# A change to a kernel

A Trainium2 kernel in raw Bass. Each change is traced through the code before it is run; then its result is given, and at the end why.

## The inputs

From the reference program:

~~~python
D_MODEL = 1024
BATCH = 1
SEQ = 512
DEPTH = 4
N_MIXERS = 3
N_HEADS = 16
HEAD_DIM = 64
Q_DIM = N_HEADS * HEAD_DIM
N_KV_HEADS = 4
GQA_GROUP = N_HEADS // N_KV_HEADS
WINDOW = 128
BLOCK = 128
GMLP_WIDTH = D_MODEL
GMLP_CHUNK = 128
GMLP_GROUPS = 8
GMLP_GROUP_DIM = GMLP_WIDTH // GMLP_GROUPS
KV_RANK = 128
IDX_HEADS = 8
IDX_DIM = 64
TOPK_MAX = 256
REL_BUCKETS = 32
REL_MAX_DIST = 128
D_FF = 2816
CONV_WIDTH = 3
EPS = 1e-6
SWA_IN = (N_HEADS + 2 * N_KV_HEADS) * HEAD_DIM
DSA_SPLITS = (Q_DIM, Q_DIM + KV_RANK, Q_DIM + KV_RANK + IDX_HEADS * IDX_DIM, Q_DIM + KV_RANK + IDX_HEADS * IDX_DIM + IDX_DIM)
DSA_IN = DSA_SPLITS[3] + IDX_HEADS
kernel_name = 'hybrid_swa_gmlp_dsa_convffn'
~~~

The reference program's inputs, by name, type and shape:

~~~text
x: float32 [1, 512, 1024]
rel_bias: float32 [32, 16]
l0_norm_pre_mix: float32 [1024]
l0_norm_post_mix: float32 [1024]
l0_attn_w_in: float32 [1024, 1536]
l0_attn_sinks: float32 [16]
l0_attn_w_out: float32 [1024, 1024]
l0_norm_pre_ffn: float32 [1024]
l0_norm_post_ffn: float32 [1024]
l0_ffn_w_up: float32 [1024, 5632]
l0_ffn_conv_w: float32 [3, 5632]
l0_ffn_conv_b: float32 [5632]
l0_ffn_w_down: float32 [2816, 1024]
l1_norm_pre_mix: float32 [1024]
l1_norm_post_mix: float32 [1024]
l1_gmlp_w_in: float32 [1024, 2048]
l1_gmlp_ln_g: float32 [1024]
l1_gmlp_ln_b: float32 [1024]
l1_gmlp_w_s: float32 [8, 128, 128]
l1_gmlp_b_s: float32 [8, 128]
l1_gmlp_w_out: float32 [1024, 1024]
l1_norm_pre_ffn: float32 [1024]
l1_norm_post_ffn: float32 [1024]
l1_ffn_w_up: float32 [1024, 5632]
l1_ffn_conv_w: float32 [3, 5632]
l1_ffn_conv_b: float32 [5632]
l1_ffn_w_down: float32 [2816, 1024]
l2_norm_pre_mix: float32 [1024]
l2_norm_post_mix: float32 [1024]
l2_dsa_w_in: float32 [1024, 1736]
l2_dsa_kv_norm: float32 [128]
l2_dsa_kidx_norm: float32 [64]
l2_dsa_w_uk: float32 [128, 16, 64]
l2_dsa_w_uv: float32 [128, 16, 64]
l2_dsa_w_out: float32 [1024, 1024]
l2_norm_pre_ffn: float32 [1024]
l2_norm_post_ffn: float32 [1024]
l2_ffn_w_up: float32 [1024, 5632]
l2_ffn_conv_w: float32 [3, 5632]
l2_ffn_conv_b: float32 [5632]
l2_ffn_w_down: float32 [2816, 1024]
l3_norm_pre_mix: float32 [1024]
l3_norm_post_mix: float32 [1024]
l3_attn_w_in: float32 [1024, 1536]
l3_attn_sinks: float32 [16]
l3_attn_w_out: float32 [1024, 1024]
l3_norm_pre_ffn: float32 [1024]
l3_norm_post_ffn: float32 [1024]
l3_ffn_w_up: float32 [1024, 5632]
l3_ffn_conv_w: float32 [3, 5632]
l3_ffn_conv_b: float32 [5632]
l3_ffn_w_down: float32 [2816, 1024]
~~~

## The kernel

This version passes the check below. Parts that the changes do not touch are left out, as marked.

~~~python
import math
from contextlib import ExitStack
import numpy as np
import concourse.bass as bass
from concourse import mybir
P = 128
D = 1024
SEQ = 512
DEPTH = 4
KT = D // P
TT = SEQ // P
HEADS = 16
HD = 64
KV_HEADS = 4
PAIRS = HEADS // 2
FF = 2816
FFT = FF // P
# ... lines 18 to 23 left out
EPS = 1e-6
RING = 4
RAW = 4
AHEAD = RING
KINDS = [i % 3 for i in range(DEPTH)]
# ... lines 29 to 34 stand in the diff
BASE = [sum(LAYER_SLABS[:i]) for i in range(DEPTH)]
DOWN = [b + n - DOWN_SLOTS for b, n in zip(BASE, LAYER_SLABS)]
SLABS = sum(LAYER_SLABS)
UNITS = PAIRS * TT
DOUBLES = UNITS // 2
# ... lines 40 to 56 left out
        tables.append(rows)
    return np.concatenate(tables, axis=1)
def build(nc, slabs, x_in, gains, conv, sinks, rel_bias, onehot, wsT, ln_g, ln_b, b_s, kv_g, kidx_g, out):
    f32, f32r, bf16 = mybir.dt.float32, mybir.dt.float32r, mybir.dt.bfloat16
    ALU = mybir.AluOpType
# ... lines 62 to 67 stand in the diff
            return ctx.enter_context(nc.sbuf_tensor(name, shape, dt))
        def sem(name):
            return ctx.enter_context(nc.semaphore(name))
# ... lines 71 to 77 stand in the diff
        act = sb("act", [P, 24, SEQ])
        act_r = nc.alloc_sbuf_tensor_at("act_r", [P, 24, SEQ], f32r, offset=act_at)
        a_hi = sb("a_hi", [P, 2, SEQ], f32r)
        a_lo = sb("a_lo", [P, 2, SEQ], f32r)
        vbuf = sb("vbuf", [P, TT, D])
        work_at = nc.sbuf_base
        work = sb("work", [P, 4, D])
        work_r = nc.alloc_sbuf_tensor_at("work_r", [P, 4, D], f32r, offset=work_at)
        bias_at = nc.sbuf_base
        bias = sb("bias", [P, HEADS, 2 * P])
        bias_r = nc.alloc_sbuf_tensor_at("bias_r", [P, HEADS, 2 * P], f32r, offset=bias_at)
        g_post_at = nc.sbuf_base
        g_post = sb("g_post", [P, D])
        g_post_r = nc.alloc_sbuf_tensor_at("g_post_r", [P, D], f32r, offset=g_post_at)
        g_pre_at = nc.sbuf_base
# ... lines 93 to 98 stand in the diff
        sink_sb = sb("sink_sb", [P, 2, HEADS])
        nsink = sb("nsink", [P, 2, HEADS])
        kv_gain = sb("kv_gain", [P, P])
        kidx_gain = sb("kidx_gain", [P, HD])
        rb_sb = sb("rb_sb", [BUCKETS, HEADS])
        ss = sb("ss", [P, 16])
# ... lines 105 to 116 left out
        ps = ctx.enter_context(nc.psum_tensor("ps", [P, 8, SEQ], f32))
        raw_in = [sem(f"raw_in{r}") for r in range(RAW)]
        hi_made = sem("hi_made")
        lo_made = sem("lo_made")
# ... lines 121 to 123 left out
        w_used = sem("w_used")
        x_loaded = [sem(f"x_loaded{t}") for t in range(TT)]
        consts_in = sem("consts_in")
# ... lines 127 to 147 left out
        xn_made = sem("xn_made")
        xn_T = sem("xn_T")
        h_hi_made = sem("h_hi_made")
        h_made = sem("h_made")
        tap2 = sem("tap2")
        tap1 = sem("tap1")
        tap0 = sem("tap0")
        silu_done = sem("silu_done")
        gated = sem("gated")
        a_hi_made = sem("a_hi_made")
        a_made = sem("a_made")
        s_made = sem("s_made")
# ... lines 160 to 165 stand in the diff
        op_lo = sem("op_lo")
        t1_hi = sem("t1_hi")
        t1_lo = sem("t1_lo")
        s1_hi = sem("s1_hi")
# ... lines 170 to 245 left out
        EXTRA = 3
        AFTER_POOL = {}
        for L in ATT:
            if KINDS[L] == 2:
                AFTER_POOL[BASE[L]] = BASE[L] + 20
        EARLY = 4
        SQUARES = TT + 2 * TT * (2 * DEPTH - 1) + TT - 1
        EARLY_TILES = {}
        for L, (b, kind) in enumerate(zip(BASE, KINDS)):
# ... lines 255 to 259 left out
        flat_bias = bias.rearrange("p h s -> p (h s)")
        flat_vbuf = vbuf.rearrange("p t d -> p (t d)")
        def early_raw(c):
            n = max(b for b in EARLY_TILES if b <= c)
            if n in BASE:
                return act[:, 8 + 2 * (c - n):10 + 2 * (c - n), :].rearrange("p a b -> p (a b)")
            return flat_bias[:, (c - n) * D:(c - n + 1) * D]
        def passed(c):
# ... lines 268 to 279 stand in the diff
            n = DOWN[L] - (DOWN_SLOTS - FFT) * L
            return n + 2 * (c - n - FFT - STEPS) + 1 if c >= n + FFT else c
        def summed(c):
            return any(n <= c < n + FFT for n in DOWN)
# ... lines 284 to 301 left out
        HALF = SEQ // 2
        def quarters(j):
            return [flat_act[:, 2 * SEQ * j + HALF * q:2 * SEQ * j + HALF * (q + 1)] for q in range(4)]
        def s1_place(j):
            return flat_bias[:, 3 * SEQ + HALF * j:3 * SEQ + HALF * (j + 1)] if j < STEPS - 1 else flat_act[:, 0:HALF]
        def pa_place(j):
            return flat_vbuf[:, SEQ * j:SEQ * (j + 1)] if j < 8 else flat_bias[:, SEQ * (j - 8):SEQ * (j - 7)]
# ... lines 309 to 325 left out
        def s1_parts(j):
            if j < S1_AHEAD:
                start = 3 * SEQ + HALF * j
                return work_r[:, 2 + j // 4, HALF * (j % 4):HALF * (j % 4 + 1)], \
                    bias_r.rearrange("p h s -> p (h s)")[:, start:start + HALF]
            q = j - S1_AHEAD
            return h_hi[:, q, 0:HALF], h_lo[:, q, 0:HALF]
        def pa_parts(j):
            r = j % PA_RING
# ... lines 335 to 340 stand in the diff
            return act[:, 17 + 2 * i, :]
        def u3_place(i):
            return act[:, 13 + 2 * i, :]
        def t1_slot(L, j):
            return DOWN[L] + FFT + j
# ... lines 346 to 394 left out
        def sw_scores_of(d):
            bank = 2 * (d % 2)
# ... lines 397 to 407 left out
        def _(sp):
# ... lines 409 to 422 left out
            def ring_slabs(first, end):
                loops = (end - first) // RAW
                with sp.Fori(0, loops) as i:
                    for r in range(RAW):
                        ring(first + r, i)
                for c in range(first + RAW * loops, end):
                    ring(c)
            def early_slabs(n):
                sets = passed(n) - 1
                if sets:
                    sp.wait_ge(early_lo, EARLY * sets)
                if n in BASE:
                    sp.wait_ge(t1_lo, STEPS * BASE.index(n))
                for j in range(EARLY):
                    sp.dma_start(early_raw(n + j), slabs[dram(n + j)]).then_inc(early_in[j], 16)
            for L, kind in enumerate(KINDS):
                n1 = BASE[L] + IN_SLABS[kind] + OUT_SLABS
# ... lines 440 to 444 left out
                else:
                    if L == 0:
                        ring_slabs(EARLY, EARLY + RAW)
                        sp.wait_ge(rows_out, 32)
                        sp.dma_start(bias[:, :, :], bias_dram[0]).then_inc(bias_in, 16)
                        ring_slabs(EARLY + RAW, EARLY + 2 * RAW)
                        sp.dma_start(conv_sb[:, :, :, :], conv).then_inc(consts_in, 16)
                        sp.dma_start(kv_gain[:, :], kv_g.partition_broadcast(P)).then_inc(consts_in, 16)
                        sp.dma_start(kidx_gain[:, :], kidx_g.partition_broadcast(P)).then_inc(consts_in, 16)
                    ring_slabs(BASE[L] + EARLY + (2 * RAW if L == 0 else 0), n1)
                    if kind == 0:
                        sp.wait_ge(sw_added, 2 * DOUBLES * (ATT[L] // 2 + 1))
# ... lines 457 to 463 stand in the diff
                    ring(second_slot(L, j))
            sp.wait_ge(x_new, TT * 2 * DEPTH + 1)
            sp.dma_start(out[0, toks(TT - 1), SEQ:D], x[:, TT - 1, SEQ:D]).then_inc(out_done, 16)
            sp.wait_ge(out_done, 16 * (TT + 1))
        @block.gpsimd
        def _(pool):
# ... lines 470 to 484 left out
            def swa_probs(L):
# ... lines 486 to 491 left out
                def part(d):
# ... lines 493 to 521 left out
            def at_probs(n):
                for d in range(DOUBLES):
                    pool.wait_ge(at_recip, d + 1)
                    for i, b in enumerate(at_tiles(d)):
                        j, probs = 2 * (d % 2) + i, at_scored(d, i)
                        pool.tensor_tensor(probs, probs, rden[:, j, :].unsqueeze(2).to_broadcast([P, 2, (b + 1) * P]),
                                           ALU.mult).then_inc(at_norm, 1)
                    if d in (5, 7):
                        split_lo(n + 16 + d // 2, n + 17 + d // 2)
            def split_lo(n, end):
                pool.wait_ge(lo_made, made(n) - 1)
                for c in range(n, end):
# ... lines 534 to 552 stand in the diff
                    pool.wait_ge(op_lo, STEPS * L + j + 1)
                    pool.dma_start(t1_place(j), even[:, 0:SEQ]).then_inc(t1_first, 16)
                    pool.wait_ge(t1_first, t1_count(L, j))
                    pool.dma_start(t1_place(j), even[:, SEQ:D], accum_op=ALU.add).then_inc(t1_in, 16)
            for L, kind in enumerate(KINDS):
                if kind == 1:
# ... lines 559 to 563 left out
                if kind == 2:
# ... lines 565 to 569 left out
                    split_lo(BASE[L] + 8, BASE[L] + 14)
                    mask_bias(ATT[L])
                    split_lo(BASE[L] + 14, BASE[L] + 18)
                if kind == 0:
# ... lines 574 to 580 stand in the diff
            squares = [0]
            def split_hi(c, i=0):
                if isinstance(i, int):
                    c, i = c + 4 * i, 0
                    if c >= SLABS:
                        return
                sc.wait_ge(raw_in[raw_slot(c)], 64 // RAW * i + raw_count(c))
                if made(c) > RING:
                    sc.wait_ge(w_used, 4 * i + (c - (RING + EARLY if early(c - RING) else RING) + 1))
                if isinstance(i, int) and summed(c):
                    L = max(k for k in range(DEPTH) if DOWN[k] <= c)
                    j, odd = divmod(c - DOWN[L], 2)
                    sc.wait_ge(t_made, t_count(L, j, 3 + odd))
                sc.activation(w_hi[:, c % RING, :], raw[:, raw_slot(c), :], ACT.Copy).then_inc(hi_made, 1)
            def split_early(c):
                n = max(b for b in EARLY_TILES if b <= c)
                sc.wait_ge(early_in[c - n], 16 * passed(n))
                sc.activation(weight(0, c), early_raw(c), ACT.Copy).then_inc(early_hi, 1)
# ... lines 599 to 616 left out
            def norm_steps(k, n):
                post = k > 0
                def root(places, source, column, done):
# ... lines 620 to 624 left out
                    sc.activation(rt[:, column:column + 1], ss[:, column:column + 1], ACT.Sqrt,
                                  bias=eps[:, 0:1], scale=1.0 / D).then_inc(done, 1)
# ... lines 627 to 843 left out
            def dsa_in(L):
# ... lines 845 to 880 left out
                def evac_q(m, used):
                    sc.wait_ge(w_used, used)
                    sc.activation(act[:, Q_AT + m, :], ps[:, 4 + m % 4, :], ACT.Copy, scale=HD ** -0.5).then_inc(q_ev, 1)
                    split_hi(used - 1 + AHEAD)
                evac_q(0, n + 7)
                for o in range(16):
# ... lines 887 to 891 left out
                    sc.activation(dst, ps[:, o % 4, :], ACT.Copy).then_inc(kvp_ev, 1)
# ... lines 893 to 896 left out
            def ffn_up(L, n0):
                def tap(c, i, e):
                    n = 4 * i + (n0 + 2 * c)
                    sc.wait_ge(w_used, n + e + 1)
                    if not e and not (isinstance(i, int) and i == 0):
                        sc.wait_ge(gated, 2 * i + (FFT * L + c - 1))
                    sc.wait_ge(consts_in, 16 * EXTRA)
# ... lines 904 to 909 stand in the diff
                def pair(c, i=0):
                    tap(c, i, 0)
                    tap(c, i, 1)
# ... lines 913 to 925 stand in the diff
                operand(L, 1)
                pair(1, end - 1)
                s1(L, 4)
                s1(L, 5)
                operand(L, 2)
                s1(L, 6)
# ... lines 932 to 943 left out
            def operand(L, j):
                if j < STEPS - 1:
                    sc.wait_ge(s_made, 5 * ((STEPS - 1) * L + j + 1))
# ... lines 947 to 953 left out
            def s1(L, j):
# ... lines 955 to 959 left out
            def ffn_down(L, k):
# ... lines 961 to 963 left out
                def t1(j):
                    slot = t1_slot(L, j)
# ... lines 966 to 973 left out
                def pa(j):
# ... lines 975 to 977 left out
                    hi, _ = pa_parts(j)
# ... lines 979 to 1060 left out
            for L, kind in enumerate(KINDS):
# ... lines 1062 to 1078 left out
                n1 = n0 + IN_SLABS[kind]
# ... lines 1080 to 1090 left out
        def _(ve):
            def split_lo(c, i=0):
                if isinstance(i, int):
                    c, i = c + 4 * i, 0
                    if c >= SLABS:
                        return
                if c in AFTER_POOL.values() and isinstance(i, int) and i == 0:
                    ve.wait_ge(lo_made, made(c) - 1)
                ve.wait_ge(hi_made, 4 * i + made(c))
                ve.tensor_tensor(w_lo[:, c % RING, :], raw[:, raw_slot(c), :], w_hi[:, c % RING, :].bitcast(f32),
                                 ALU.subtract).then_inc(lo_made, 1)
            def split_early(c):
                ve.wait_ge(early_hi, early_made(c))
                ve.tensor_tensor(weight(1, c), early_raw(c), weight(0, c).bitcast(f32),
                                 ALU.subtract).then_inc(early_lo, 1)
            def norm_steps(k):
                p0, q0 = TT * (k - 1), TT * k
                if k == 0:
                    ve.wait_ge(gains_in, 16)
                else:
                    ve.wait_ge(gains_in, 32 * k + (16 if k < 2 * DEPTH else 0))
                def y(t):
                    ve.wait_ge(post_rt, p0 + t + 1)
# ... lines 1114 to 1119 stand in the diff
                def add(t):
                    ve.wait_ge(post_y, p0 + t + 1)
                    ve.tensor_tensor(x[:, t, :], x[:, t, :], work[:, 0, :], ALU.add).then_inc(x_new, 1)
                def norm(t):
                    ve.wait_ge(pre_rt, q0 + t + 1)
# ... lines 1125 to 1128 left out
                    ve.scalar_tensor_tensor(work[:, 2 + t % 2, :], x[:, t, :], rinv[:, 4 + t:5 + t], g_pre[:, :],
                                            ALU.mult, ALU.mult).then_inc(xn_made, 1)
                def lo(t):
                    ve.wait_ge(h_hi_made, q0 + t + 1)
                    ve.tensor_tensor(h_lo[:, :, toks(t)], ps[:, 2 * t:2 * t + 2, :].rearrange(
                        "p a (k t) -> p (a k) t", t=P), h_hi[:, :, toks(t)].bitcast(f32), ALU.subtract).then_inc(h_made, 1)
                def last_tile():
                    t = TT - 1
                    ve.wait_ge(squared, SQUARES + 1)
                    ve.tensor_scalar(ms[:, t:t + 1], ss[:, t:t + 1], 1.0 / D, EPS, ALU.mult, ALU.add).then_inc(tail_ms, 1)
                    ve.wait_ge(x_new, p0 + t)
                    for half in range(2):
                        ve.wait_ge(squared, SQUARES + 1 + half)
                        cols = slice(half * SEQ, (half + 1) * SEQ)
                        ve.tensor_tensor(work[:, 0, cols], ps[:, 2 * t + half, :], g_post[:, cols], ALU.mult).then_inc(tail_z, 1)
# ... lines 1144 to 1146 left out
                    for half in range(2):
                        ve.wait_ge(tail_z, half + 1)
                        cols = slice(half * SEQ, (half + 1) * SEQ)
# ... lines 1150 to 1152 left out
            def norms(k, n):
                y, add, norm, lo, last_tile = norm_steps(k)
# ... lines 1155 to 1162 left out
            def down(n0, tiles, a0, first=False):
                def a_part(c, i=0):
                    hi, lo = input_places(c, tiles)
# ... lines 1166 to 1390 left out
            def dsa_in(L):
# ... lines 1392 to 1445 left out
                for b in reversed(range(1, TT)):
                    ve.wait_ge(top_rep, (rounds - 1) * (TT - 1) + b)
                    ve.tensor_scalar(mask[:, b - 1, 0:(b + 1) * P], act[:, SC_AT + b - 1, 0:(b + 1) * P],
                                     0.5 * (FUTURE + TAKEN), MASKED, ALU.is_gt, ALU.mult).then_inc(mask_made, 1)
            def ffn_up(L, n0):
                def taps(c, i):
                    par = c % 2
                    u0 = 4 * i + (UP_SLABS * L + 2 * c)
                    for tap, done, before, sh in ((1, tap1, tap2, 1), (0, tap0, tap1, 2)):
                        for e in range(2):
                            y = work[:, par, e * SEQ + sh:(e + 1) * SEQ]
                            t = 4 * i + (2 * c + e)
# ... lines 1458 to 1463 stand in the diff
                    ve.tensor_tensor(act[:, 2 * i + c, :], work[:, c % 2, 0:SEQ], work[:, c % 2, SEQ:D],
                                     ALU.mult).then_inc(gated, 1)
                def pair(c, i=0):
                    taps(c, i)
# ... lines 1468 to 1479 stand in the diff
                s1(L, 1)
                first_sum(L, 0)
                s1(L, 2)
                s1(L, 3)
                operand(L, 1)
# ... lines 1485 to 1509 left out
            def s1(L, j):
                hi, lo = s1_parts(j)
                ve.wait_ge(s1_hi, STEPS * L + j + 1)
                ve.tensor_tensor(lo, s1_place(j), hi.bitcast(f32), ALU.subtract).then_inc(s1_lo, 1)
            def operand(L, j):
                hi, lo = op_parts(j)
                ve.wait_ge(op_hi, STEPS * L + j + 1)
                ve.tensor_tensor(lo, act[:, 2 * j:2 * j + 2, :], hi.bitcast(f32), ALU.subtract).then_inc(op_lo, 1)
            def first_sum(L, j):
                even = DOWN[L] + 2 * j
                b11, b12 = raw[:, raw_slot(even), 0:SEQ], raw[:, raw_slot(even), SEQ:D]
# ... lines 1521 to 1524 left out
            def odd_sum(L, j):
                even, odd = DOWN[L] + 2 * j, DOWN[L] + 2 * j + 1
                b12, b22 = raw[:, raw_slot(even), SEQ:D], raw[:, raw_slot(odd), SEQ:D]
                ve.wait_ge(raw_in[raw_slot(odd)], raw_count(odd))
                ve.tensor_tensor(b22, b22, b12, ALU.subtract).then_inc(t_made, 1)
            def next_sum(L, j):
                even, odd = DOWN[L] + 2 * j, DOWN[L] + 2 * j + 1
                b11, b12 = raw[:, raw_slot(even), 0:SEQ], raw[:, raw_slot(even), SEQ:D]
# ... lines 1533 to 1535 left out
            def last_sum(L, j):
                even, odd = DOWN[L] + 2 * j, DOWN[L] + 2 * j + 1
                b21, t2 = raw[:, raw_slot(odd), 0:SEQ], raw[:, raw_slot(even), SEQ:D]
                ve.wait_ge(t_made, t_count(L, j, 3))
                ve.tensor_tensor(b21, b21, t2, ALU.add).then_inc(t_made, 1)
            def ffn_down(L, k):
                n0, n = DOWN[L], DOWN[L] + DOWN_SLOTS
                def t1(j):
                    slot = t1_slot(L, j)
# ... lines 1545 to 1551 left out
                def pa(j):
                    hi, lo = pa_parts(j)
# ... lines 1554 to 1566 left out
                def c12(i):
                    ve.wait_ge(m_done, (TT - 1) * (k - 1) + i + 1)
                    ve.tensor_tensor(ps[:, 5 + 2 * i, :], ps[:, 2 * i + 1, :], p1_place(i), ALU.subtract).then_inc(c12_made, 1)
                def c22(i):
                    ve.wait_ge(c21_made, 2 * L + i + 1)
                    ve.wait_ge(c12_made, 2 * L + i + 1)
                    ve.tensor_tensor(ps[:, 2 * i + 1, :], ps[:, 2 * i + 1, :], d_place(i), ALU.subtract).then_inc(c22_made, 1)
# ... lines 1574 to 1683 left out
        def _(pe):
            def forward(c, i, bank, part=range(KT), cols=slice(0, SEQ)):
                s = c % RING
                if part[0] == 0:
                    pe.wait_ge(lo_made, 4 * i + made(c))
                for k in part:
                    hi, lo = w_hi[:, s, k * P:(k + 1) * P], w_lo[:, s, k * P:(k + 1) * P]
                    pe.matmul(ps[:, bank, cols], hi, h_hi[:, k, cols], start=k == 0, stop=False)
                    pe.matmul(ps[:, bank, cols], hi, h_lo[:, k, cols], start=False, stop=False)
                    last = pe.matmul(ps[:, bank, cols], lo, h_hi[:, k, cols], start=False, stop=k == KT - 1)
                if part[-1] == KT - 1:
                    last.then_inc(w_used, 1)
# ... lines 1696 to 2078 left out
            def dsa_in(L):
# ... lines 2080 to 2108 left out
                for o in range(16):
                    slab, m = n + 7 + o // 8, o % 8
                    s = slab % RING
                    if m == 0:
                        pe.wait_ge(lo_made, made(slab))
# ... lines 2114 to 2116 left out
                    if o < 8:
                        cols = slice(m * P, (m + 1) * P)
                        parts = [(w_hi[:, s, cols], a_hi[:, 0, :]), (w_hi[:, s, cols], a_lo[:, 0, :]),
                                 (w_lo[:, s, cols], a_hi[:, 0, :])]
                    else:
                        cols = slice((m % 2) * SEQ, (m % 2 + 1) * SEQ)
# ... lines 2123 to 2127 left out
                for m in range(1, PAIRS - 1):
# ... lines 2129 to 2131 left out
                        pe.wait_ge(q_ev, PAIRS * a + m - 3)
                    forward(n + 8 + m, 0, 4 + m % 4)
            def ffn_up(L, n0):
                def pair(c, i=0):
                    par = c % 2
# ... lines 2137 to 2145 stand in the diff
                def product(bank, parts, at, slot, cols, begin, end, onto=False):
                    hi, lo = parts
                    s = slot % RING
                    pe.matmul(ps[:, bank, :], hi[at], w_hi[:, s, cols], start=begin, stop=False, skip_group_check=onto)
                    pe.matmul(ps[:, bank, :], hi[at], w_lo[:, s, cols], start=False, stop=False, skip_group_check=onto)
                    return pe.matmul(ps[:, bank, :], lo[at], w_hi[:, s, cols], start=False, stop=end, skip_group_check=onto)
# ... lines 2152 to 2203 left out
                for i in range(2):
                    p1(j, i).then_inc(p1_done, 1)
                    done = p6(j, i)
# ... lines 2207 to 2295 left out
    def forward(w):
        n = w.shape[1] // P
        return list(w.reshape(KT, P, n, P).transpose(2, 1, 0, 3).reshape(n, P, D))
# ... lines 2299 to 2301 left out
    slabs = []
    for L, kind in enumerate(KINDS):
# ... lines 2304 to 2324 left out
    for L in range(DEPTH):
        gains += [get[f"l{L}_{n}"] for n in ("norm_pre_mix", "norm_post_mix", "norm_pre_ffn", "norm_post_ffn")]
    conv = []
    for L in range(DEPTH):
# ... lines 2329 to 2347 left out
~~~

## The check

Each version is built for the chip and then run in the instruction-level simulator with its race detector on. The run must end, and the outputs must be finite and agree with the reference within bounds. A version can fail by a data race, a semaphore race, a deadlock, NaN or inf, wrong values, a read of memory that it has not written, or a refusal by the build. The simulator fills memory that was never written with NaN and refuses most reads of bytes that still belong to an earlier tile.

## Change 1, to the kernel above

~~~diff
--- before.py
+++ after.py
@@ -29,6 +29,9 @@
 IN_SLABS = {0: 12, 1: 16, 2: 16}
 OUT_SLABS = D // P
 UP_SLABS = 2 * FFT
+FAST, FAST_END = 4, 18
+FASTS = (FAST_END - FAST) // 2
+PARTS = "a11", "x1", "x2", "x3", "x4"
 STEPS = FFT // 2
 DOWN_SLOTS = FFT + 2 * STEPS
 LAYER_SLABS = [IN_SLABS[k] + OUT_SLABS + UP_SLABS + DOWN_SLOTS for k in KINDS]
@@ -62,6 +65,7 @@
     ACT = mybir.ActivationFunctionType
     AX = mybir.AxisListType
     bias_dram = [nc.dram_tensor(f"bias_dram{t}", [P, HEADS, 2 * P], f32, kind="Internal").ap() for t in range(2)]
+    x_dram = nc.dram_tensor("x_dram", [TT, P, D], f32, kind="Internal").ap()
     bias_rows = nc.dram_tensor("bias_rows", [HEADS, 2 * REV], f32, kind="Internal").ap()
     with ExitStack() as ctx:
         def sb(name, shape, dt=f32):
@@ -71,7 +75,9 @@
         raw = sb("raw", [P, RAW, D])
         w_hi = sb("w_hi", [P, RING, D], f32r)
         w_lo = sb("w_lo", [P, RING, D], f32r)
+        x_at = nc.sbuf_base
         x = sb("x", [P, TT, D])
+        x_r = nc.alloc_sbuf_tensor_at("x_r", [P, TT, D], f32r, offset=x_at)
         h_hi = sb("h_hi", [P, KT, SEQ], f32r)
         h_lo = sb("h_lo", [P, KT, SEQ], f32r)
         act_at = nc.sbuf_base
@@ -93,6 +99,7 @@
         g_pre = sb("g_pre", [P, D])
         g_pre_r = nc.alloc_sbuf_tensor_at("g_pre_r", [P, D], f32r, offset=g_pre_at)
         conv_sb = sb("conv_sb", [P, DEPTH, UP_SLABS, 4])
+        conv_neg = sb("conv_neg", [P, DEPTH, FASTS, 3])
         ident = sb("ident", [P, P])
         ident16 = sb("ident16", [P, P], bf16)
         same_tile = sb("same_tile", [P, P])
@@ -160,6 +167,21 @@
         s_last = sem("s_last")
         kept_last = sem("kept_last")
         t_made = sem("t_made")
+        neg_made = sem("neg_made")
+        x_out = sem("x_out")
+        x_back = sem("x_back")
+        in_sum = sem("in_sum")
+        in_hi = sem("in_hi")
+        in_lo = sem("in_lo")
+        x1_in = sem("x1_in")
+        x3_in = sem("x3_in")
+        x4_in = sem("x4_in")
+        part_hi_made = {name: sem(f"{name}_hi") for name in PARTS}
+        part_lo_made = {name: sem(f"{name}_lo") for name in PARTS}
+        up_x2 = sem("up_x2")
+        up_mm = sem("up_mm")
+        up_copy = sem("up_copy")
+        up_c = sem("up_c")
         t1_first = sem("t1_first")
         t1_in = sem("t1_in")
         op_hi = sem("op_hi")
@@ -268,12 +290,14 @@
             return sum(n <= c for n in EARLY_TILES)
         def early(c):
             return any(0 <= c - n < EARLY for n in EARLY_TILES)
+        def loaded(c):
+            return c + 1 - EARLY * passed(c) - STEPS * sum(n + FFT + STEPS <= c for n in DOWN)
         def made(c):
-            return c + 1 - EARLY * passed(c) - STEPS * sum(n + FFT + STEPS <= c for n in DOWN)
+            return loaded(c) - sum(up_slab(L, q, e) <= c for L in range(DEPTH) for q in range(FAST, FAST_END, 2) for e in range(2))
         def raw_slot(c):
-            return (made(c) - 1) % RAW
+            return (loaded(c) - 1) % RAW
         def raw_count(c):
-            return 16 * ((made(c) - 1) // RAW + 1)
+            return 16 * ((loaded(c) - 1) // RAW + 1)
         def dram(c):
             L = max(i for i in range(DEPTH) if BASE[i] <= c)
             c -= (DOWN_SLOTS - FFT) * L
@@ -335,6 +359,41 @@
             if r < 4:
                 return h_hi[:, 2 * r:2 * r + 2, HALF:SEQ], h_lo[:, 2 * r:2 * r + 2, HALF:SEQ]
             return (part[:, r - 4, :].rearrange("p (a b) -> p a b", a=2) for part in (a_hi, a_lo))
+        def fast(L, q):
+            return FASTS * L + (q - FAST) // 2
+        def up_slab(L, q, e=0):
+            return BASE[L] + IN_SLABS[KINDS[L]] + OUT_SLABS + 2 * q + e
+        def up_bank(q, e):
+            return (0 if q // 2 % 2 else 4) + e
+        def sum_place():
+            return act[:, 19, :]
+        def kept_sum(n):
+            return flat_bias[:, 2 * SEQ + HALF * n:2 * SEQ + HALF * (n + 1)] if n < 2 else act[:, 18, 0:HALF]
+        def part_source(L, q, name):
+            row2, row1 = raw_slot(up_slab(L, q)), raw_slot(up_slab(L, q, 1))
+            return {"a11": raw[:, row1, :], "x1": raw[:, row2, :], "x2": sum_place(),
+                    "x3": raw[:, row1, 0:SEQ], "x4": raw[:, row1, SEQ:D]}[name]
+        def part_places(L, q, name):
+            if name in ("x2", "x3"):
+                return a_hi[:, ("x2", "x3").index(name), :], a_lo[:, ("x2", "x3").index(name), :]
+            slot = up_slab(L, q, name == "a11") % RING
+            cols = slice(0, SEQ) if name == "x4" else slice(0, D)
+            return w_hi[:, slot, cols], w_lo[:, slot, cols]
+        def up_parts(L, q, name):
+            if name in ("x2", "x3", "x4"):
+                return part_places(L, q, name)
+            row, half = {"a11": ("a11", 0), "a12": ("a11", 1), "x1": ("x1", 0), "a22": ("x1", 1)}[name]
+            return tuple(part[:, SEQ * half:SEQ * (half + 1)] for part in part_places(L, q, row))
+        def h_quarter(ks, ts):
+            return tuple(part[:, KT // 2 * ks:KT // 2 * (ks + 1), HALF * ts:HALF * (ts + 1)] for part in (h_hi, h_lo))
+        def in_parts(n):
+            pair = ((g_post_r[:, :], g_pre_r[:, :]), (x_r[:, 0, :], x_r[:, 1, :]),
+                    (work_r[:, 2, :], work_r[:, 3, :]), (x_r[:, 2, :], x_r[:, 3, :]))[n]
+            return tuple(part.rearrange("p (k t) -> p k t", t=HALF) for part in pair)
+        def whole(ks, ts):
+            return vbuf.rearrange("p t d -> p (t d)").rearrange("p (k t) -> p k t", t=SEQ)[
+                :, KT // 2 * ks:KT // 2 * (ks + 1), HALF * ts:HALF * (ts + 1)]
+        IN_PLACES = (0, 0), (0, 1), (1, 1), (1, 0)
         def p1_place(i):
             return act[:, 5 + 2 * i, :]
         def d_place(i):
@@ -457,7 +516,25 @@
                     else:
                         sp.wait_ge(at_added, 2 * DOUBLES)
                     early_slabs(n1)
-                ring_slabs(n1 + EARLY, DOWN[L] + FFT)
+                ring_slabs(n1 + EARLY, up_slab(L, FAST))
+                for q in range(FAST, FAST_END + 2, 2):
+                    for e in range(2):
+                        c = up_slab(L, q, e)
+                        if q == FAST:
+                            sp.wait_ge(lo_made, made(c - RAW))
+                        elif e:
+                            sp.wait_ge(part_lo_made["x3"], fast(L, q - 2) + 1)
+                            sp.wait_ge(part_lo_made["x4"], fast(L, q - 2) + 1)
+                        else:
+                            sp.wait_ge(part_lo_made["x1"], fast(L, q - 2) + 1)
+                            sp.wait_ge(up_x2, fast(L, q - 2) + 1)
+                        sp.dma_start(raw[:, raw_slot(c), :], slabs[dram(c)]).then_inc(raw_in[raw_slot(c)], 16)
+                    if q < FAST_END:
+                        for e in range(2):
+                            c = up_slab(L, q + 1, e)
+                            sp.wait_ge(lo_made, made(c - RAW))
+                            sp.dma_start(raw[:, raw_slot(c), :], slabs[dram(c)]).then_inc(raw_in[raw_slot(c)], 16)
+                ring_slabs(up_slab(L, FAST_END + 1), DOWN[L] + FFT)
                 for j in range(STEPS):
                     if j == RAW and L + 1 < DEPTH:
                         early_slabs(n2)
@@ -534,19 +611,40 @@
                     pool.wait_ge(hi_made, made(c))
                     pool.tensor_tensor(w_lo[:, c % RING, :], raw[:, raw_slot(c), :], w_hi[:, c % RING, :].bitcast(f32),
                                        ALU.subtract).then_inc(lo_made, 1)
-            def down_sums(L):
-                for j in range(STEPS - 1):
-                    a21, a11, a22, a12 = quarters(j)
-                    s1, kept, s4 = s1_place(j), pa_place(j)[:, 0:HALF], pa_place(j)[:, HALF:SEQ]
-                    done = 5 * ((STEPS - 1) * L + j)
-                    pool.wait_ge(gated, FFT * L + 2 * j + 2)
-                    pool.tensor_tensor(s1, a21, a22, ALU.add).then_inc(s_made, 1)
-                    pool.tensor_copy(kept, a12).then_inc(s_made, 1)
-                    pool.tensor_tensor(a21, a11, a21, ALU.subtract).then_inc(s_made, 1)
-                    pool.wait_ge(s_made, done + 2)
-                    pool.tensor_tensor(a12, s1, a11, ALU.subtract).then_inc(s_made, 1)
-                    pool.wait_ge(s_made, done + 4)
-                    pool.tensor_tensor(s4, kept, a12, ALU.subtract).then_inc(s_made, 1)
+            def down_sums(L, j):
+                a21, a11, a22, a12 = quarters(j)
+                s1, kept, s4 = s1_place(j), pa_place(j)[:, 0:HALF], pa_place(j)[:, HALF:SEQ]
+                done = 5 * ((STEPS - 1) * L + j)
+                pool.wait_ge(gated, FFT * L + 2 * j + 2)
+                if j == 0:
+                    pool.wait_ge(in_lo, 4 * (L + 1))
+                pool.tensor_tensor(s1, a21, a22, ALU.add).then_inc(s_made, 1)
+                pool.tensor_copy(kept, a12).then_inc(s_made, 1)
+                pool.tensor_tensor(a21, a11, a21, ALU.subtract).then_inc(s_made, 1)
+                pool.wait_ge(s_made, done + 2)
+                pool.tensor_tensor(a12, s1, a11, ALU.subtract).then_inc(s_made, 1)
+                pool.wait_ge(s_made, done + 4)
+                pool.tensor_tensor(s4, kept, a12, ALU.subtract).then_inc(s_made, 1)
+            def up_sums(L):
+                def x1(q):
+                    even = up_slab(L, q)
+                    slot = raw_slot(even)
+                    pool.wait_ge(raw_in[slot], raw_count(even))
+                    pool.dma_start(raw[:, slot, 0:SEQ], slabs[dram(even)][:, SEQ:D], accum_op=ALU.add).then_inc(x1_in, 16)
+                def x3_x4(q):
+                    row1 = raw_slot(up_slab(L, q, 1))
+                    pool.wait_ge(part_lo_made["a11"], fast(L, q) + 1)
+                    pool.wait_ge(up_x2, fast(L, q) + 1)
+                    pool.dma_start(raw[:, row1, 0:SEQ], slabs[dram(up_slab(L, q))][:, 0:SEQ], accum_op=ALU.add).then_inc(x3_in, 16)
+                    pool.dma_start(raw[:, row1, SEQ:D], sum_place(), accum_op=ALU.add).then_inc(x4_in, 16)
+                x1(FAST)
+                for q in range(FAST, FAST_END, 2):
+                    x3_x4(q)
+                    if q + 2 < FAST_END:
+                        x1(q + 2)
+                    down_sums(L, (q - FAST) // 2)
+                for j in range(FASTS, STEPS - 1):
+                    down_sums(L, j)
             def first_sums(L):
                 for j in range(T1_DMA, STEPS):
                     even = slabs[dram(DOWN[L] + 2 * j)]
@@ -574,7 +672,7 @@
                     swa_probs(L)
                 elif kind == 2:
                     at_probs(BASE[L])
-                down_sums(L)
+                up_sums(L)
                 first_sums(L)
         @block.scalar
         def _(sc):
@@ -904,6 +1002,80 @@
                     t = 4 * i + (2 * c + e)
                     sc.activation(work[:, c % 2, e * SEQ:(e + 1) * SEQ], ps[:, 2 * (c % 2) + e, :], ACT.Identity,
                                   bias=conv_sb[:, L, t, 3:4], scale=conv_sb[:, L, t, 2:3]).then_inc(tap2, 1)
+                def fast_tap(q, e):
+                    sc.wait_ge(up_c, 3 * fast(L, q) + 2 + e)
+                    if not e:
+                        sc.wait_ge(up_mm, 5 * fast(L, q) + 4)
+                        sc.wait_ge(gated, FFT * L + q - 1)
+                    sc.wait_ge(neg_made, 1)
+                    scale = conv_sb[:, L, 2 * q + 1, 2:3] if e else conv_neg[:, L, (q - FAST) // 2, 2:3]
+                    sc.activation(work[:, q % 2, e * SEQ:(e + 1) * SEQ], ps[:, up_bank(q, e), :], ACT.Identity,
+                                  bias=conv_sb[:, L, 2 * q + e, 3:4], scale=scale).then_inc(tap2, 1)
+                def copy(q, n):
+                    if n == 2:
+                        sc.wait_ge(w_used, up_slab(L, q) + 2)
+                    else:
+                        sc.wait_ge(up_mm, 5 * fast(L, q) + (1, 3)[n])
+                    if q > FAST:
+                        sc.wait_ge(up_c, 3 * fast(L, q - 2) + (1, 3, 2)[n])
+                    sc.activation(kept_sum(n), ps[:, up_bank(q, 0), 0:HALF], ACT.Copy).then_inc(up_copy, 1)
+                def part_hi(q, name):
+                    even, odd = up_slab(L, q), up_slab(L, q, 1)
+                    if name == "a11":
+                        sc.wait_ge(raw_in[raw_slot(odd)], raw_count(odd))
+                        if q > FAST:
+                            sc.wait_ge(up_mm, 5 * fast(L, q - 2) + 2)
+                        else:
+                            sc.wait_ge(w_used, up_slab(L, q - 2) + 2)
+                    elif name == "x1":
+                        sc.wait_ge(x1_in, 16 * (fast(L, q) + 1))
+                        if q > FAST:
+                            sc.wait_ge(up_mm, 5 * fast(L, q - 2) + 5)
+                        else:
+                            sc.wait_ge(w_used, up_slab(L, q - 2) + 1)
+                    elif name == "x2":
+                        sc.wait_ge(up_x2, fast(L, q) + 1)
+                        if q > FAST:
+                            sc.wait_ge(up_mm, 5 * fast(L, q - 2) + 3)
+                        else:
+                            sc.wait_ge(w_used, up_slab(L, q - 2) + 1)
+                    elif name == "x3":
+                        sc.wait_ge(x3_in, 16 * (fast(L, q) + 1))
+                        sc.wait_ge(w_used, up_slab(L, q - 2) + 2)
+                    else:
+                        sc.wait_ge(x4_in, 16 * (fast(L, q) + 1))
+                        sc.wait_ge(w_used, even + 1)
+                    sc.activation(part_places(L, q, name)[0], part_source(L, q, name), ACT.Copy)                      .then_inc(part_hi_made[name], 1)
+                def in_high(n):
+                    sc.wait_ge(in_sum, 8 * L + 5 + n)
+                    sc.wait_ge(x_out, 16 * TT * (L + 1))
+                    hi, _ = in_parts(n)
+                    sc.activation(hi, whole(*IN_PLACES[n]), ACT.Copy).then_inc(in_hi, 1)
+                def period(q):
+                    i = q // 2
+                    tap(1, i - 1, 1)
+                    split_hi(up_slab(L, q + 1))
+                    silu(1, i - 1)
+                    copy(q, 0)
+                    part_hi(q, "x3")
+                    split_hi(up_slab(L, q + 1, 1))
+                    copy(q, 1)
+                    part_hi(q, "x4")
+                    copy(q, 2)
+                    if q + 2 < FAST_END:
+                        part_hi(q + 2, "a11")
+                        part_hi(q + 2, "x2")
+                        fast_tap(q, 0)
+                        part_hi(q + 2, "x1")
+                        fast_tap(q, 1)
+                    else:
+                        fast_tap(q, 0)
+                        sc.wait_ge(up_mm, 5 * fast(L, q) + 5)
+                        split_hi(up_slab(L, q + 2))
+                        fast_tap(q, 1)
+                        split_hi(up_slab(L, q + 2, 1))
+                    silu(0, i)
+                    tap(1, i, 0)
                 def silu(c, i):
                     sc.wait_ge(tap0, 4 * i + (UP_SLABS * L + 2 * c + 1))
                     sc.activation(work[:, c % 2, 0:SEQ], work[:, c % 2, 0:SEQ], ACT.Silu).then_inc(silu_done, 1)
@@ -913,13 +1085,31 @@
                     split_hi(n0 + 2 * c + AHEAD, i)
                     silu(c, i)
                     split_hi(n0 + 2 * c + 1 + AHEAD, i)
+                for t in range(TT):
+                    sc.wait_ge(xn_made, TT * (2 * L + 1) + t + 1)
+                    sc.dma_start(x_dram[t], x[:, t, :]).then_inc(x_out, 16)
                 end = FFT // 2 - 1
-                for c in range(2):
-                    pair(c)
-                with sc.Fori(1, end - 1) as i:
-                    for c in range(2):
-                        pair(c, i)
+                pair(0)
+                pair(1)
+                for n in range(4):
+                    in_high(n)
+                tap(0, 1, 0)
+                part_hi(FAST, "x1")
+                tap(0, 1, 1)
+                part_hi(FAST, "a11")
+                silu(0, 1)
+                part_hi(FAST, "x2")
+                tap(1, 1, 0)
+                for q in range(FAST, FAST_END, 2):
+                    period(q)
+                tap(1, end - 2, 1)
+                split_hi(up_slab(L, FAST_END + 1))
+                silu(1, end - 2)
+                split_hi(up_slab(L, FAST_END + 1, 1))
                 pair(0, end - 1)
+                sc.wait_ge(w_used, up_slab(L, FAST_END))
+                for t in range(TT):
+                    sc.dma_start(x[:, t, :], x_dram[t]).then_inc(x_back, 16)
                 operand(L, 0)
                 for j in range(4):
                     s1(L, j)
@@ -1114,6 +1304,8 @@
                     ve.reciprocal(rinv[:, t:t + 1], rt[:, t:t + 1]).then_inc(post_r, 1)
                     if t > 0:
                         ve.wait_ge(x_new, p0 + t)
+                    elif k > 0 and k % 2 == 0:
+                        ve.wait_ge(x_back, 8 * TT * k)
                     ve.wait_ge(post_r, p0 + t + 1)
                     ve.scalar_tensor_tensor(two(work[:, 0, :]), ps[:, 2 * t:2 * t + 2, :], rinv[:, t:t + 1],
                                             two(g_post[:, :]), ALU.mult, ALU.mult).then_inc(post_y, 1)
@@ -1458,6 +1650,85 @@
                             ve.wait_ge(before, u0 + e + 1)
                             ve.scalar_tensor_tensor(y, ps[:, 2 * par + e, 0:SEQ - sh], conv_sb[:, L, t, tap:tap + 1], y,
                                                     ALU.mult, ALU.add).then_inc(done, 1)
+                def slab_taps(q, e):
+                    u = UP_SLABS * L + 2 * q + e + 1
+                    inside = FAST <= q < FAST_END and q % 2 == 0
+                    bank = up_bank(q, e) if inside else 2 * (q % 2) + e
+                    for tap, done, earlier, sh in ((1, tap1, tap2, 1), (0, tap0, tap1, 2)):
+                        y = work[:, q % 2, e * SEQ + sh:(e + 1) * SEQ]
+                        t = 2 * q + (1 if inside else e)
+                        scale = conv_neg[:, L, (q - FAST) // 2, tap:tap + 1] if inside and not e else conv_sb[:, L, t, tap:tap + 1]
+                        ve.wait_ge(earlier, u)
+                        ve.scalar_tensor_tensor(y, ps[:, bank, 0:SEQ - sh], scale, y, ALU.mult, ALU.add).then_inc(done, 1)
+                def c11(q):
+                    o = ps[:, up_bank(q, 1), 0:HALF]
+                    ve.wait_ge(w_used, up_slab(L, q) + 1)
+                    ve.wait_ge(up_copy, 3 * fast(L, q) + 1)
+                    ve.tensor_tensor(o, o, kept_sum(0), ALU.add).then_inc(up_c, 1)
+                def c22(q):
+                    ve.wait_ge(up_copy, 3 * fast(L, q) + 3)
+                    ve.tensor_tensor(ps[:, up_bank(q, 0), HALF:SEQ], ps[:, up_bank(q, 1), HALF:SEQ], kept_sum(2), ALU.add)                      .then_inc(up_c, 1)
+                def c12(q):
+                    o = ps[:, up_bank(q, 1), HALF:SEQ]
+                    ve.wait_ge(up_mm, 5 * fast(L, q) + 5)
+                    ve.tensor_tensor(o, o, kept_sum(1), ALU.add).then_inc(up_c, 1)
+                def part_lo(q, name):
+                    hi, lo = part_places(L, q, name)
+                    ve.wait_ge(part_hi_made[name], fast(L, q) + 1)
+                    ve.tensor_tensor(lo, part_source(L, q, name), hi.bitcast(f32), ALU.subtract).then_inc(part_lo_made[name], 1)
+                def x2(q):
+                    row2, row1 = raw_slot(up_slab(L, q)), raw_slot(up_slab(L, q, 1))
+                    ve.wait_ge(x1_in, 16 * (fast(L, q) + 1))
+                    ve.wait_ge(raw_in[row1], raw_count(up_slab(L, q, 1)))
+                    if q > FAST:
+                        ve.wait_ge(part_lo_made["x2"], fast(L, q))
+                    ve.tensor_tensor(sum_place(), raw[:, row2, 0:SEQ], raw[:, row1, 0:SEQ], ALU.add).then_inc(up_x2, 1)
+                def join(n):
+                    place = IN_PLACES[n]
+                    hi, lo = h_quarter(*place)
+                    ve.wait_ge(h_made, TT * (2 * L + 2))
+                    ve.tensor_tensor(whole(*place), hi.bitcast(f32), lo.bitcast(f32), ALU.add).then_inc(in_sum, 1)
+                def differ(n):
+                    b11, b12, b22, b21 = (whole(*place) for place in IN_PLACES)
+                    ve.wait_ge(in_sum, 8 * L + 4 + n)
+                    if n == 0:
+                        ve.tensor_tensor(b11, b11, b12, ALU.subtract).then_inc(in_sum, 1)
+                    elif n == 1:
+                        ve.tensor_tensor(b12, b22, b12, ALU.subtract).then_inc(in_sum, 1)
+                    elif n == 2:
+                        ve.scalar_tensor_tensor(b22, b11, -1.0, b22, ALU.mult, ALU.subtract).then_inc(in_sum, 1)
+                    else:
+                        ve.scalar_tensor_tensor(b21, b22, -1.0, b21, ALU.mult, ALU.subtract).then_inc(in_sum, 1)
+                def in_low(n):
+                    hi, lo = in_parts(n)
+                    ve.wait_ge(in_hi, 4 * L + n + 1)
+                    ve.tensor_tensor(lo, whole(*IN_PLACES[n]), hi.bitcast(f32), ALU.subtract).then_inc(in_lo, 1)
+                def period(q):
+                    i = q // 2
+                    slab_taps(q - 1, 1)
+                    split_lo(up_slab(L, q + 1))
+                    gate(1, i - 1)
+                    part_lo(q, "x3")
+                    split_lo(up_slab(L, q + 1, 1))
+                    c11(q)
+                    part_lo(q, "x4")
+                    c22(q)
+                    if q + 2 < FAST_END:
+                        x2(q + 2)
+                        part_lo(q + 2, "a11")
+                        part_lo(q + 2, "x2")
+                        slab_taps(q, 0)
+                        c12(q)
+                        part_lo(q + 2, "x1")
+                        slab_taps(q, 1)
+                    else:
+                        slab_taps(q, 0)
+                        c12(q)
+                        split_lo(up_slab(L, q + 2))
+                        slab_taps(q, 1)
+                        split_lo(up_slab(L, q + 2, 1))
+                    gate(0, i)
+                    slab_taps(q + 1, 0)
                 def gate(c, i):
                     ve.wait_ge(silu_done, 2 * i + (FFT * L + c + 1))
                     ve.wait_ge(tap0, 4 * i + (UP_SLABS * L + 2 * c + 2))
@@ -1468,12 +1739,36 @@
                     split_lo(n0 + 2 * c + AHEAD, i)
                     gate(c, i)
                     split_lo(n0 + 2 * c + 1 + AHEAD, i)
+                if L == 0:
+                    ve.wait_ge(consts_in, 16 * EXTRA)
+                    ve.tensor_scalar(conv_neg[:, :, :, :], conv_sb.rearrange("p l (q e) f -> p l q e f", e=2)[
+                        :, :, FAST:FAST_END:2, 0, 0:3], -1.0, None, ALU.mult).then_inc(neg_made, 1)
                 end = FFT // 2 - 1
-                for c in range(2):
-                    pair(c)
-                with ve.Fori(1, end - 1) as i:
-                    for c in range(2):
-                        pair(c, i)
+                for n in range(4):
+                    join(n)
+                pair(0)
+                differ(0)
+                differ(1)
+                pair(1)
+                differ(2)
+                differ(3)
+                in_low(0)
+                in_low(1)
+                in_low(2)
+                x2(FAST)
+                taps(0, 1)
+                part_lo(FAST, "x1")
+                gate(0, 1)
+                part_lo(FAST, "a11")
+                in_low(3)
+                part_lo(FAST, "x2")
+                slab_taps(FAST - 1, 0)
+                for q in range(FAST, FAST_END, 2):
+                    period(q)
+                slab_taps(FAST_END - 1, 1)
+                split_lo(up_slab(L, FAST_END + 1))
+                gate(1, end - 2)
+                split_lo(up_slab(L, FAST_END + 1, 1))
                 pair(0, end - 1)
                 operand(L, 0)
                 s1(L, 0)
@@ -2137,9 +2432,44 @@
                     pe.wait_ge(tap0, 4 * i + (UP_SLABS * L + 2 * c - 2))
                     forward(n0 + 2 * c, i, 2 * par)
                     forward(n0 + 2 * c + 1, i, 2 * par + 1)
-                with pe.Fori(1, FFT // 2) as i:
-                    for c in range(2):
-                        pair(c, i)
+                def product(q, e, half, name, operand, begin, onto=False):
+                    o = ps[:, up_bank(q, e), HALF * half:HALF * (half + 1)]
+                    (hi, lo), (b_hi, b_lo) = up_parts(L, q, name), operand
+                    for k in range(KT // 2):
+                        w = slice(k * P, (k + 1) * P)
+                        pe.matmul(o, hi[:, w], b_hi[:, k, :], start=begin and k == 0, stop=False, skip_group_check=onto)
+                        pe.matmul(o, hi[:, w], b_lo[:, k, :], start=False, stop=False, skip_group_check=onto)
+                        last = pe.matmul(o, lo[:, w], b_hi[:, k, :], start=False, stop=k == KT // 2 - 1, skip_group_check=onto)
+                    return last
+                for c in range(2):
+                    pair(c, 1)
+                for q in range(FAST, FAST_END, 2):
+                    even, f = up_slab(L, q), fast(L, q)
+                    if q >= FAST + 4:
+                        pe.wait_ge(tap0, UP_SLABS * L + 2 * (q - 4) + 2)
+                    pe.wait_ge(part_lo_made["a11"], f + 1)
+                    product(q, 0, 0, "a11", h_quarter(0, 0), True).then_inc(up_mm, 1)
+                    product(q, 1, 0, "a12", h_quarter(1, 0), True).then_inc(up_mm, 1)
+                    pe.wait_ge(up_copy, 3 * f + 1)
+                    pe.wait_ge(part_lo_made["x2"], f + 1)
+                    pe.wait_ge(in_lo, 4 * L + 4)
+                    product(q, 0, 0, "x2", in_parts(2), False, True).then_inc(up_mm, 1)
+                    pe.wait_ge(part_lo_made["x1"], f + 1)
+                    product(q, 1, 1, "x1", in_parts(0), True).then_inc(w_used, 1)
+                    pe.wait_ge(up_copy, 3 * f + 2)
+                    pe.wait_ge(part_lo_made["x3"], f + 1)
+                    product(q, 0, 0, "x3", in_parts(1), False, True).then_inc(w_used, 1)
+                    pe.wait_ge(tap0, UP_SLABS * L + 2 * q)
+                    forward(even + 2, 0, 2)
+                    pe.wait_ge(up_c, 3 * f + 2)
+                    product(q, 0, 0, "a22", in_parts(3), False, True).then_inc(up_mm, 1)
+                    pe.wait_ge(part_lo_made["x4"], f + 1)
+                    product(q, 1, 1, "x4", h_quarter(1, 1), False, True).then_inc(up_mm, 1)
+                    forward(even + 3, 0, 3)
+                for q in range(FAST_END, FFT):
+                    pe.wait_ge(tap0, UP_SLABS * L + 2 * q - 2)
+                    forward(up_slab(L, q), 0, 2 * (q % 2))
+                    forward(up_slab(L, q, 1), 0, 2 * (q % 2) + 1)
             def ffn_down(L, k):
                 n0 = DOWN[L]
                 low, high = slice(0, SEQ), slice(SEQ, D)
~~~

### Trace

1. Hunks in order.
   - Constants: FAST=4, FAST_END=18, FASTS=7.
   - New `x_dram`, alias `x_r`, `conv_neg` (336 bytes per partition) and 23 semaphores.
   - `made` splits into `loaded` (raw slots) and `made` (lo_made counts).
   - Place helpers use g_post/g_pre, x, work rows 2-3, vbuf, a_hi/a_lo, act rows 18 and 19, and bias 1024:1536.
   - sp: explicit raw loads for q=4..18.
   - Pool: `down_sums(L, j)` interleaved with accumulating DMAs.
   - sc: x save and restore, operand high parts, `period`.
   - `y(0)` gains an `x_back` wait.
   - ve: sums, low parts, `period`.
   - pe: seven products per fast q in banks 4,5 or 0,1, with plain slabs in banks 2,3.

2. Is the algebra right? Write slab 2q as E=[E1|E2] and slab 2q+1 as O=[O1|O2]. Then x1=E1+E2, x2=x1+O1, x3=O1+E1, x4=O2+x2. With A1=O and A2=-E these are -S1, -S2, S3, S4. `differ` leaves b11-b12=-T1, b22-b12=T3, -b11'-b22=-T2, and -b22'-b21=T4. The first bank collects O1·B11, x2·(-T2), x3·T3 and E2·T4, which is C21 of -E. `c22` adds x1·(-T1) to the sum kept after x3, `c12` adds the sum kept after x2, and `c11` adds O1·B11 to O2·B21. The first bank holds minus the even output.

3. Is that sign undone? `conv_neg` takes q=4,6,..,16 (seven entries), e=0, taps 0:3, times -1. `fast_tap` and `slab_taps` use it for e=0, and the bias stays `2*q+e`. DVE reads `conv_neg` only after `tap2`, which follows sc's `neg_made` wait. The signs agree.

4. Written bits: a11 starts bank (q,0) and a12 starts bank (q,1). x1 starts bank (q,1) again in its second half. That clears the bits of the whole bank but not the a12 data, as the Trainium skill's PSUM page says. Nothing accumulates on the first half afterwards, only DVE's `c11` adds there. x4 accumulates where x1 set the bits, and x2, x3, a22 where a11 set them.

5. Can two engines meet in a bank? For q=4 (f=0 when L=0), copy 0 reads bank 4 after up_mm 1 while a12 writes bank 5. x2 waits up_copy 1. Copy 1 waits up_mm 3 and x3 waits up_copy 2. `c11` on bank 5 waits w_used after x1, while PE moves to bank 4. Copy 2 waits for x3, `c22` waits up_copy 3, and a22 waits up_c 2. `c12` waits up_mm 5. `fast_tap(4,1)` waits up_c 3, and `fast_tap(4,0)` waits up_c 2 and up_mm 4. All are ordered.

6. Bank reuse: q=6 has `up_bank`=0, last used by q=2, and PE has no `tap0` wait at its head. PE did wait tap0≥8 inside q=4, which covers q=2 and q=3. q=8 waits tap0≥10, the end of q=4. Tail q=18 returns to banks 0,1, whose last user is q=14, and waits tap0≥34, the end of q=16. The edges hold.

7. Raw ring: `loaded` still counts every slab, so up_slab(q+2,e) reuses the slot of up_slab(q,e). sp reloads the even row after `part_lo_made["x1"]` and `up_x2`. It reloads the odd row after x3 and x4 low parts, which also follow the accumulating DMAs. For q=4 it waits `lo_made` of up_slab(2,e), and at q=18 it waits on fast(16)+1=7L+7. For the unseen `ring`, up_slab(19) follows tenant up_slab(17), and both lie beyond the fast slabs, so made(c)-4 equals made(c-4).

8. Do the accumulating DMAs race? x1 waits for the raw row. x3 and x4 wait for the a11 low part and `up_x2`, the readers of the odd row. x4 reads act row 19, and `x2(q+2)` overwrites it only after DVE's `part_lo(q,"x4")`, which depends on `x4_in`. Each semaphore has one transfer in flight at a time. No shared count arises.

9. Weight slots: a11(q+2) waits for the a12 product, up_mm 5f+2. x1(q+2) waits up_mm 5f+5, after a22 and x4. x4 overwrites only the x1 half, after w_used even+1, leaving a22 in place. x2 and x3 wait for their own earlier products. Splits of plain slabs wait for c-4. PE increments w_used four times per fast q (x1, x3, two forwards), matching four slab numbers.

10. Could it deadlock? In period q sc goes tap(q-1,1), split, silu, copy 0, x3, split, copy 1, x4, copy 2. Copy 0 needs a11, prepared a period earlier, and after q=4 also `c11` of the previous fast q. PE's x1 needs copy 0, x3 needs copy 1 and the x3 low part. DVE reaches `c11` after x3's low part and x4's after that. x2(q+2) needs the load of the even row, which sp issues after low x1(q) alone, and pool's x1(q+2) precedes `down_sums`. `down_sums` at q needs gated q-2. `part_hi(q+2,"x1")` waits for x4(q), whose low part DVE has already made. For q=16, sc interleaves `fast_tap`, the split of 18 and `fast_tap`, while DVE's `c12` comes before its split. No cycle appears at first, middle or last trip.

11. x as scratch: sc saves each tile after its xn_made. `in_high` waits x_out 64(L+1) before any write of x_r rows. Restore waits w_used up_slab(18), so forward(even+3) of q=16 and, by PE's order, every reader of `in_parts` is done. DVE's `y(0)` at k=2L+2 waits 8·4·k=64(L+1), the full count, before `add(0)`. The next save follows that in turn, so `x_dram` is not overwritten while being read.

12. vbuf, work, act: `join` waits h_made, and `down_sums(0)` waits `in_lo` 4(L+1) before writing vbuf. kept_sum 0 and 1 occupy bias 1024:1536, between pa_place(9)'s end at 1024 and s1_place(0) at 1536. Rows 18 and 19 become gated outputs only at q=18 and 19. Work rows 2-3 are taken over by `s1` after the same w_used wait as the restore.

13. The g_post/g_pre loads stand in unprinted lines, as does `op_parts`. The f32r aliases of both already existed in the passing code; when reloads are issued cannot be settled. The norms wait `gains_in`, and `in_high(0)` follows DVE's last read of both. The space and semaphore totals cannot be formed; growth is small. Operands are legal: 4×256 shapes match, pool touches no PSUM, and DVE takes at most one PSUM input. `c22` reads bank (q,1) and SBUF.

14. Weighing: no fault emerges on the printed lines. The riskiest access is the use of x and the gains as matmul operands. For x it is closed by `sc.wait_ge(w_used, up_slab(L, FAST_END))` and `ve.wait_ge(x_back, 8 * TT * k)`. The remaining doubt is the hidden gain loads. The forecast is a pass.

Verdict before the run: it passes the check (chance of passing: 77 in 100).

### Result

The version passed the check. It also gave the right result on a Trainium2 chip.

## Why change 1 passed

A near version deadlocked:

~~~text
DeadlockException: Deadlock detected!
simulate(): machine quiescent with 50 timeline(s) still parked — deadlock:
  core 0 I-1241: parked on SemWait { wait: SyncWait { sync_type: semaphore, id: 147, ant_name: Some("gated"), wait_mode: sem_ge_imm, wait_value: Some(20), wait_reg: None }, receive_overhead_ns: 35 }
  core 0 I-13521: parked on SemWait { wait: SyncWait { sync_type: semaphore, id: 105, ant_name: Some("lo_made"), wait_mode: sem_ge_imm, wait_value: Some(53), wait_reg: None }, receive_overhead_ns: 29 }
[cut]
~~~

From that version to this one:

~~~diff
--- before.py
+++ after.py
@@ -2467,6 +2467,8 @@
                     product(q, 1, 1, "x4", h_quarter(1, 1), False, True).then_inc(up_mm, 1)
                     forward(even + 3, 0, 3)
-                for c in range(FAST_END, FFT):
-                    pair(c % 2, c // 2)
+                for q in range(FAST_END, FFT):
+                    pe.wait_ge(tap0, UP_SLABS * L + 2 * q - 2)
+                    forward(up_slab(L, q), 0, 2 * (q % 2))
+                    forward(up_slab(L, q, 1), 0, 2 * (q % 2) + 1)
             def ffn_down(L, k):
                 n0 = DOWN[L]
~~~

The fragile place is the new count behind `lo_made`. Fast slabs no longer raise it, so `made` subtracts them by slab number. `forward` waits for `4 * i + made(c)`, and that sum is right only if no fast slab lies between `c` and `c + 4 * i`. The tail closes this with `forward(up_slab(L, q), 0, 2 * (q % 2))`. For layer 0 and q=18 the slab is 56, and the wait is 57-4-14=39.

The near version called `pair(c % 2, c // 2)`, so pair(0, 9) waited for 36+made(20)=36+17=53, which is 14 too many. Its `tap0` wait was the same 34 in both versions. With PE stopped before slab 56, the ring of four lets `lo_made` reach at most made(59)=42. `gated` stops at 18, which fits the parked wait for 20, likely Pool's `down_sums` at j=9.

The printed `lo_made` wait of 53 is also out of reach. It equals the formula for pair(0, 9), the first wait. The message names no engine and is cut, so the pairing rests on that number. The rule comes from the code.

The trace in hindsight. The forecast was right. One sentence of step 10 is wrong: sp issues the even-row load not after low x1(q) alone but also after `up_x2`, as step 7 says, and `x2(q+2)` also waits for the odd row, which sp loads after the x3 and x4 low parts. DVE makes all of these before it reaches `x2(q+2)`, so the step's conclusion is unharmed. Steps 7 and 9 came nearest to the deciding point: the `loaded`/`made` split, and four `w_used` increments for each fast q. Neither worked out the `lo_made` value in the PE tail, which is 39 for slab 56, so the near version's fault was not tested. Step 10's "No cycle appears at first, middle or last trip" holds, but it rests on that unchecked count. Steps 5, 6, 8 and 11 recount correctly: `tap0` 8, 10 and 34, and `x_back` 64(L+1). Step 13 rested on left-out gain loads and `op_parts`; the passing run shows no fault there in the simulator, and the chip gave the right result.

To carry over. When a change takes some slabs out of a semaphore's count, recompute every wait written as a base count plus a loop stride, and check that no removed slab lies between the base and the slab meant.
